# A change to a kernel

A Trainium2 kernel in raw Bass. Each change is traced through the code before it is run; then its result is given, and at the end why.

## The inputs

From the reference program:

~~~python
D_MODEL = 1024
BATCH = 1
SEQ = 128
DEPTH = 1
DEC_BATCH = 1
DEC_SEQ = 1024
PAST_LEN = 128
GRID_W = 64
EPS = 1e-6
NEG_INF = -1e30
NA_HEADS = 6
NA_DIM = 64
NA_WIDTH = NA_HEADS * NA_DIM
NA_ROWS = 8
NA_COLS = 16
NA_QBLOCK = 16
NA_KBLOCK = 32
RPB_ROWS = 2 * NA_ROWS - 1
RPB_COLS = 2 * NA_COLS - 1
CTX_QBLOCK = 128
ML_HEADS = 4
ML_DIM = 96
ML_WIDTH = ML_HEADS * ML_DIM
ML_CHUNK = 64
ML_FORGET_BIAS = 3.0
POOL_WINDOWS = (2, 4, 8, 16)
POOL_GROUPS = 4
POOL_DIM = 64
POOL_WIDTH = POOL_GROUPS * POOL_DIM
MIX_WIDTH = NA_WIDTH + ML_WIDTH + POOL_WIDTH
N_GATE_COLS = 4 * ML_HEADS
IN_COLS = 3 * NA_WIDTH + 4 * ML_WIDTH + N_GATE_COLS + POOL_WIDTH
N_EXPERTS = 16
N_EXPERT_GROUPS = 4
EXPERTS_PER_GROUP = N_EXPERTS // N_EXPERT_GROUPS
TOP_K = 2
D_EXPERT = 512
ADA_DIM = 6 * D_MODEL
kernel_name = 'hybrid_na_mlstm_pool_moe_diffusion_step'
~~~

The reference program's inputs, by name, type and shape:

~~~text
x_prompt: float32 [1, 128, 1024]
x_sample: float32 [1, 1024, 1024]
cache_k_attn: float32 [1, 1, 128, 6, 64]
cache_v_attn: float32 [1, 1, 128, 6, 64]
state_mlstm_C: float32 [1, 1, 2, 4, 96, 96]
state_mlstm_n: float32 [1, 1, 2, 4, 96]
state_mlstm_m: float32 [1, 1, 2, 4]
c: float32 [1, 1024]
c_ctx: float32 [1024]
w_ada: float32 [1, 1024, 6144]
b_ada: float32 [1, 6144]
norm1: float32 [1, 1024]
w_in: float32 [1, 1024, 2960]
b_in: float32 [1, 2960]
rpb: float32 [1, 6, 15, 31]
ml_norm: float32 [1, 384]
w_pool: float32 [1, 4, 64, 64]
pool_scale: float32 [1, 256]
w_out: float32 [1, 1024, 1024]
norm2: float32 [1, 1024]
w_router: float32 [1024, 16]
b_router: float32 [16]
w_gate: float32 [1, 16, 1024, 512]
w_up: float32 [1, 16, 1024, 512]
w_down: float32 [1, 16, 512, 1024]
final_norm: float32 [1024]
~~~

## The kernel

This version passes the check below. Parts that the changes do not touch are left out, as marked.

~~~python
from contextlib import ExitStack
import numpy as np
import concourse.bass as bass
from concourse import mybir
F32 = mybir.dt.float32
U32 = mybir.dt.uint32
I32 = mybir.dt.int32
ALU = mybir.AluOpType
ACT = mybir.ActivationFunctionType
AX = mybir.AxisListType
P = 128
D = 1024
KD = D // P
LAT, CTX = 1024, 128
TOK = LAT + CTX
NT = TOK // P
CTX_TILE = NT - 1
EPS = 1e-6
NEG = -1e30
BANK = 512
SB_COLUMNS = 52992
HEADS, HD = 6, 64
AW = HEADS * HD
GRID_W, ROWS = 64, 16
KROWS, KCOLS = 8, 16
# ... lines 26 to 31 stand in the diff
MW = MH * MD
MA = MD + 1
# ... lines 34 to 39 stand in the diff
C_KB, C_VB, C_OB, C_TAIL = C_QB + MW, C_QB + 2 * MW, C_QB + 3 * MW, C_QB + 4 * MW
TAIL = N_GATES + PW
NE, EG, EPG, DF = 16, 4, 4, 512
KF = DF // P
CAP = P + P // 2
EXTRA = CAP - P
REGION = TOK
SLOTS = NE * REGION
PAD = 2 * CAP
PAIRS = NE // 2
MAX_OVER = 2 * TOK // (CAP + 1)
OVERS = MAX_OVER + 1
CHUNKS_OF_REGION = REGION // CAP
class Steps:
    def __init__(self, engine, sem, n=0):
        self.engine, self.sem, self.n = engine, sem, n
    def on(self, engine):
        self.engine = engine
        return self
    def add(self, instruction):
        instruction.then_inc(self.sem, 1)
        self.n = self.n + 1
        return instruction
    def settle(self):
        self.engine.wait_ge(self.sem, self.n)
    def link(self, instruction):
        self.add(instruction)
        self.settle()
# ... lines 68 to 73 stand in the diff
        self.at += n
        self.high = max(self.high, self.at)
        assert self.at <= self.columns, (self.at, self.columns)
        if len(shape) == 2:
            a = a.rearrange("p (a b) -> p a b", a=shape[0])
        if len(shape) == 3:
            a = a.rearrange("p (a b c) -> p a b c", a=shape[0], b=shape[1])
        return a
def bc(ap, shape):
    return ap.to_broadcast(list(shape))
def program(nc, x_all, cache_k, cache_v, state_C, state_n, state_m, c_both, w_ada, b_ada, norm1, w_in, b_in,
            rpb_pad, ml_norm, w_pool, pool_scale, w_out, norm2, w_router, b_router, w_gate, w_up, w_down,
            final_norm, k_ident, k_before, k_iota, k_pad, k_sel, k_scanmask, k_reset, k_winmask, k_band, k_over_ids, k_token_ids, k_slot_fill, k_expert_rows,
            y_all, out_k, out_v, out_C, out_n, out_m):
    ctx = ExitStack()
    with ctx, nc.allow_non_contiguous_dma(reason="biases, states and modulation inputs as columns"):
        sb = ctx.enter_context(nc.sbuf_tensor("sb", [P, SB_COLUMNS], F32))
        ps = ctx.enter_context(nc.psum_tensor("ps", [P, 8 * BANK], F32))
        ar = Arena(sb, SB_COLUMNS)
        def sem(name):
            return ctx.enter_context(nc.semaphore(name))
        first_sems = []
        def first_sem(name):
            first_sems.append(nc.alloc_semaphore(name))
            return first_sems[-1]
        def bank(n, cols=BANK, at=0):
            return ps[:, n * BANK + at:n * BANK + at + cols]
        mod_rows = nc.dram_tensor("mod_rows", [2, 6 * D], F32, kind="Internal").ap()
        rpb_rows = nc.dram_tensor("rpb_rows", [HEADS * RPB_R, GRID_W, PADW], F32, kind="Internal").ap()
# ... lines 103 to 105 left out
        ident = ar.take([P])
# ... lines 107 to 115 left out
        slots_zeroed = sem("slots_zeroed")
        out_stored = sem("out_stored")
        stored = [0]
# ... lines 119 to 133 left out
        ar.at = CCP_AT
# ... lines 135 to 145 left out
        mod_stored = sem("mod_stored")
# ... lines 147 to 169 left out
        with nc.Block() as block:
            @block.sync
            def _(sp):
# ... lines 173 to 179 left out
                sp.dma_start(w_first, w_in.rearrange("(k p) n -> p k n", p=P)[:, :, C_QA:C_QA + AW]).then_inc(w_first_in, 16)
# ... lines 181 to 184 left out
            def _(act):
                st = act_steps.on(act)
                act.dma_start(ident, k_ident).then_inc(const_ready, 16)
# ... lines 188 to 200 left out
                def scaled_x(t):
                    nc.scalar.activation(x_res[:, t, :], x_res[:, t, :], ACT.Copy, scale=y0[:, t:t + 1]).then_inc(xn_act, 1)
                act.wait_ge(r_ready, 1)
                scaled_x(1)
                for t in range(NT):
                    act.wait_ge(x_turned1, t + 1)
                    nc.scalar.activation(hT[:, 0:4, t * P:(t + 1) * P], bank(2 * (t % 2)).rearrange("p (k t) -> p k t", k=4), ACT.Copy).then_inc(ht_act, 1)
# ... lines 208 to 216 left out
            def _(dve):
# ... lines 218 to 232 left out
                def parts(n):
                    dve.wait_ge(part_mm, n + 1)
                    nc.vector.tensor_copy(pm[n % 2], bank(4 + n % 2)).then_inc(part_cp, 1)
                def columns(n):
# ... lines 237 to 239 left out
                    src = bank(6)[:, 8 * n:8 * n + 8].rearrange("p (k v) -> p k v", v=2)
# ... lines 241 to 269 left out
            def _(pe):
                pe.wait_ge(const_ready, 48)
                def parts(n):
                    pe.wait_ge(ada_loaded[n], 16)
                    if n >= 2:
                        pe.wait_ge(part_cp, n - 1)
                    multiply_ada(n, bank(4 + n % 2), early[n])
# ... lines 277 to 302 left out
        def load_rows_of(rows, parts, sp, loaded):
            for row, part in zip(rows, parts[::-1]):
                sp.dma_start(row, mod_row(part)).then_inc(loaded, 16)
        ar.at = mark_h
# ... lines 307 to 310 left out
        qaT, kaT = ar.take([3, TOK]), ar.take([3, TOK + P])
        va = ar.take([NT, AW])
        after_attention_in = ar.at
        pin = ar.take([NT, PW])
        after_proj = ar.at
        wring = [ar.take([KD, AW]) for _ in range(2)]
# ... lines 317 to 325 left out
        groups = [("T", C_QA, AW), ("N", C_OB, MW), ("T", C_KA, AW), ("N", C_VA, AW), ("S", C_QB, MW), ("S", C_KB, MW),
                  ("N", C_VB, MW), ("N", C_TAIL, TAIL)]
        units = []
        for g, (kind, c0, n) in enumerate(groups):
            if kind != "N":
# ... lines 331 to 334 left out
        last_of = {g: max(i for i, u in enumerate(units) if u[0] == g) for g in range(len(groups))}
        w_loaded = [sem(f"w_loaded{s}") for s in range(2)]
        by_block = [i for i, u in enumerate(units) if groups[u[0]][0] == "S"]
        bias_loaded, shifted = sem("bias_loaded"), sem("heads_shifted")
        proj_mm, proj_evac = sem("proj_mm"), sem("proj_evac")
        sig_exp, zeros_ready = sem("sig_exp"), sem("zeros_ready")
        ring = [sb[:, RING_AT + n * KD * BANK:RING_AT + (n + 1) * KD * BANK].rearrange("p (k n) -> p k n", k=KD) for n in range(2)]
        mrow = sb[:, MROW_AT:MROW_AT + 4 * D]
        nrow = pin.rearrange("p t n -> p (t n)")[:, 0:D]
        mrow_in = sem("mod_bias_in")
        pm = block_of
        REST = len(BLOCKS) - EARLY
        EVERY = 4
        U_BANKS = 6
        def parts_after(i):
            n, r = divmod(i - (EVERY - 1), EVERY)
# ... lines 351 to 356 stand in the diff
            def _(sp):
                src = w_in.rearrange("(k p) n -> p k n", p=P)
                sp.dma_start(mln, bass.AP(ml_norm.tensor, 0, [[0, P], [1, MW]])).then_inc(bias_loaded, 16)
                sp.dma_start(bias_a, b_in[0:2 * AW].rearrange("(b p) -> p b", p=P)).then_inc(bias_loaded, 16)
                sp.dma_start(bias_b, b_in[C_QB:C_QB + 2 * MW].rearrange("(b p) -> p b", p=P)).then_inc(bias_loaded, 16)
                for c0, at in ofs.items():
                    n = TAIL if c0 == C_TAIL else MW
                    sp.dma_start(bias_row[:, at:at + n], bass.AP(b_in.tensor, c0, [[0, P], [1, n]])).then_inc(bias_loaded, 16)
                def load_ada(n):
                    b = BLOCKS[EARLY + n]
                    sp.dma_start(ring[n % 2], ada_src[:, :, b * BANK:(b + 1) * BANK]).then_inc(ada_loaded[n % 2], 16)
                def load_group(g):
                    _, c0, n = groups[g]
                    sp.dma_start(wring[g % 2][:, :, 0:n], src[:, :, c0:c0 + n]).then_inc(w_loaded[g % 2], 16)
                sp.dma_start(nrow[0:2], bass.AP(norm2.tensor, 0, [[0, 2], [1, D]])).then_inc(mrow_in, 16)
                sp.dma_start(mrow[0:2], bass.AP(b_ada.tensor, 2 * D, [[0, 2], [1, 4 * D]])).then_inc(mrow_in, 16)
                load_ada(0)
# ... lines 374 to 380 stand in the diff
                        sp.wait_ge(part_mm, EARLY + n + 1)
                        load_ada(n + 2)
                    for g in range(3, len(groups)):
                        if last_of[g - 2] == i:
                            sp.wait_ge(proj_mm, i + 1)
                            load_group(g)
# ... lines 387 to 393 stand in the diff
                for i, (g, b, m, t0, tn) in enumerate(units):
                    if g not in seen:
                        seen.add(g)
                        if g == 0:
                            pe.wait_ge(w_first_in, 16)
                        else:
                            pe.wait_ge(w_loaded[g % 2], 16 * ((g + 1) // 2))
                    if i >= U_BANKS:
                        pe.wait_ge(proj_evac, i - U_BANKS + 1)
                    w = wring[g % 2] if g else w_first
# ... lines 404 to 410 left out
                    last.then_inc(proj_mm, 1)
# ... lines 412 to 422 left out
            @block.gpsimd
            def _(pool):
                nc.gpsimd.memset(zero_tile, 0.0).then_inc(zeros_ready, 1)
                nc.gpsimd.memset(gi, 0.0).then_inc(zeros_ready, 1)
                nc.gpsimd.memset(gf, 0.0).then_inc(zeros_ready, 1)
                pool.wait_ge(zeros_ready, 3)
                pool.dma_start(slot_info.rearrange("(p c) o -> p (c o)", p=P), k_slot_fill).then_inc(slots_zeroed, 16)
# ... lines 430 to 436 stand in the diff
            def _(act):
                act.wait_ge(proj_evac, last_of[1] + 1)
                nc.scalar.activation(og, og, ACT.Exp, scale=-1.0).then_inc(sig_exp, 1)
                for n, i in enumerate(by_block):
                    g, b, _, t0, tn = units[i]
                    dst = qbT if groups[g][1] == C_QB else kbT
                    act.wait_ge(proj_evac, i + 1)
                    for row, h, to, rows in HEAD_PIECES[b]:
                        ins = nc.scalar.activation(dst[to:to + rows, h, t0:t0 + tn], block_of[n % 2][row:row + rows, 0:tn], ACT.Copy)
                    ins.then_inc(shifted, 1)
            @block.vector
            def _(dve):
# ... lines 449 to 452 left out
                for i, (g, b, m, t0, tn) in enumerate(units):
                    dve.wait_ge(proj_mm, i + 1)
                    c0 = groups[g][1]
                    p = bank(i % U_BANKS)
                    if groups[g][0] != "N":
# ... lines 458 to 460 left out
                        else:
                            col = (0 if c0 == C_QB else MW // P) + b
                            bias = bias_b[:, col:col + 1]
                            scale = float(MD) ** -0.5 if c0 == C_QB else 1.0
                        if groups[g][0] == "T":
                            dst = qaT if c0 == C_QA else kaT
                            ins = nc.vector.tensor_scalar(dst[:, b, t0:t0 + tn], p[:, 0:tn], bias, scale, ALU.add, ALU.mult)
                        else:
                            n = by_block.index(i)
                            if n >= 2:
                                dve.wait_ge(shifted, n - 1)
                            ins = nc.vector.tensor_scalar(block_of[n % 2][:, 0:tn], p[:, 0:tn], bias, scale, ALU.add, ALU.mult)
                    else:
                        row = bias_row[:, ofs[c0]:ofs[c0] + m]
                        if c0 == C_VA:
                            ins = nc.vector.tensor_tensor(va[:, b, :], p[:, 0:m], row, ALU.add)
                        elif c0 == C_VB:
                            if b == 0:
                                dve.wait_ge(zeros_ready, 4)
                            ins = nc.vector.tensor_tensor(vb[:, b, :, 0:MD], p[:, 0:m].rearrange("p (h d) -> p h d", h=MH),
                                                          row.rearrange("p (h d) -> p h d", h=MH), ALU.add)
                        elif c0 == C_OB:
                            ins = nc.vector.tensor_tensor(og[:, b, :], p[:, 0:m], row, ALU.add)
                        else:
# ... lines 485 to 489 left out
                            ins = nc.vector.tensor_tensor(pin[:, b, :], p[:, N_GATES:TAIL], row[:, N_GATES:TAIL], ALU.add)
                    ins.then_inc(proj_evac, 1)
# ... lines 492 to 498 left out
                    if n is not None:
                        dve.wait_ge(mod_mm, EARLY + n + 1)
                        at = (BLOCKS[EARLY + n] - EARLY) * BANK
                        row = mrow[0:2, at:at + BANK]
                        nc.vector.tensor_tensor(row, row, bank(7)[0:2], ALU.add).then_inc(mod_evac, 1)
                        if n == REST - 1:
                            dve.wait_ge(mod_evac, REST)
                            row = mrow[0:2, 2 * D:3 * D]
                            nc.vector.scalar_tensor_tensor(out=row, in0=row, scalar=1.0, in1=nrow[0:2], op0=ALU.add, op1=ALU.mult).then_inc(mod_ready, 1)
                    if last_of[1] < i <= last_of[1] + NT:
                        o = og[:, i - last_of[1] - 1, :]
                        if i == last_of[1] + 1:
                            dve.wait_ge(sig_exp, 1)
                        st.link(nc.vector.tensor_scalar(o, o, 1.0, None, ALU.add))
                        st.link(nc.vector.reciprocal(o, o))
                        st.link(nc.vector.tensor_tensor(o, o, mln, ALU.mult))
# ... lines 515 to 608 stand in the diff
            for t in range(NT):
                for h in (2 * j, 2 * j + 1):
                    if t == CTX_TILE:
                        att.append((h, t, None, 0, 0))
                    elif 2 * t in LOCALS:
# ... lines 614 to 654 stand in the diff
                    pair = [(HD * n, 2 * n) + att[2 * p + n] for n in range(2)]
                    if pair[0][4] is None:
                        for row, base, h, t, _, _, _ in pair:
                            nc.tensor.matmul(bank(base)[:, 0:P], qaT[row:row + HD, h // 2, t * P:(t + 1) * P], kaT[row:row + HD, h // 2, LAT:TOK],
                                             start=True, stop=True).then_inc(s_mm, 1)
                        return
                    for row, base, h, t, r0, _, _ in pair:
                        nc.tensor.matmul(bank(base), qaT[row:row + HD, h // 2, t * P:(t + 1) * P],
                                         kaT[row:row + HD, h // 2, r0 * GRID_W:r0 * GRID_W + BANK], start=True, stop=True)
                    for row, base, h, t, r0, rows, _ in pair:
                        if rows * GRID_W > BANK:
                            tail = r0 * GRID_W + BANK
                            k = kaT[row:row + HD, h // 2, tail:tail + P]
                            k = bass.AP(k.tensor, k.offset, [list(k.ap[0]), [TOK - tail, 2], [1, P]])
                            out = bank(base + 1)[:, 0:2 * P].rearrange("p (n k) -> p n k", n=2)
                        else:
                            k, out = kaT[row:row + HD, h // 2, TOK:TOK + P], bank(base + 1)[:, 0:P]
                        nc.tensor.matmul(out, qaT[row:row + HD, h // 2, t * P:(t + 1) * P], k, start=True, stop=True).then_inc(s_mm, 1)
# ... lines 673 to 682 left out
                def weigh(i):
# ... lines 684 to 694 left out
                    nc.tensor.matmul(out, pt[i % 2][:, n, :], v, start=(n == 0), stop=True).then_inc(pv_mm, 1)
# ... lines 696 to 706 left out
            def _(act):
                def exps(i):
# ... lines 709 to 712 left out
                    nc.scalar.activation(pr[i % 2][:, 0:n + P], sc[i % 2][:, 0:n + P], ACT.Exp, bias=stat[:, i, 1:2],
                                         accum_out=stat[:, i, 2:3]).then_inc(probs, 1)
                def copy_turned(i):
# ... lines 716 to 719 left out
                    nc.scalar.activation(pt[i % 2][:, 0:c, :], bank(4)[:, 0:c * P].rearrange("p (j t) -> p j t", j=c), ACT.Copy).then_inc(p_cp_act, 1)
                exps(0)
                exps(1)
                for i in range(len(att)):
                    copy_turned(i)
                    if i + 2 < len(att):
                        exps(i + 2)
# ... lines 727 to 735 stand in the diff
                    if t == 0:
                        dve.wait_ge(tab_ready, h + 1)
                    dve.wait_ge(s_mm, i + 1)
                    if i >= 2:
                        dve.wait_ge(probs, i - 1)
                    base = 2 * (i % 2) * BANK
                    m = stat[:, i, 0:1]
                    if n:
                        ins = nc.vector.tensor_tensor_reduce(
                            out=sc[i % 2][:, 0:n], in0=ps[:, base:base + n],
                            in1=tab[h % 4][:, slot:slot + nrows, :].rearrange("p s k -> p (s k)"), scale=1.0, scalar=-3e38,
                            op0=ALU.add, op1=ALU.max, accum_out=stat[:, i, 3:4])
                        st.link(ins)
                        nc.vector.tensor_scalar(sc[i % 2][:, n:n + P], ps[:, base + n:base + n + P], 0.0, stat[:, i, 3:4],
                                                ALU.add, ALU.max, accum_out=m).then_inc(s_read, 1)
                    else:
                        nc.vector.tensor_scalar(sc[i % 2][:, 0:P], ps[:, base:base + P], 0.0, None,
                                                ALU.add, ALU.max, accum_out=m).then_inc(s_read, 1)
                    dve.wait_ge(s_read, i + 1)
                    nc.vector.tensor_scalar(stat[:, i, 1:2], m, -1.0, None, ALU.mult).then_inc(negmax, 1)
                def copy_turned(i):
# ... lines 757 to 760 left out
                    if n > 4:
                        nc.vector.tensor_copy(pt[i % 2][:, 4:n, :], bank(5)[:, 0:(n - 4) * P].rearrange("p (j t) -> p j t", j=n - 4)).then_inc(p_cp_dve, 1)
                def normalise(i):
# ... lines 764 to 767 left out
                    nc.vector.tensor_scalar(mix[:, t, h * HD:(h + 1) * HD], bank(6 + i % 2)[:, 0:HD], stat[:, i, 3:4], None, ALU.mult).then_inc(att_out, 1)
# ... lines 769 to 777 left out
        ar.at = after_mlstm_in
# ... lines 779 to 784 left out
        ar_top.at = ar.columns - 8 * TOK - NT * MW
        ar.columns = ar_top.at
# ... lines 787 to 795 left out
        with nc.Block() as block:
            @block.sync
            def _(sp):
# ... lines 799 to 804 left out
                sp.dma_start(out_m[0, :, None], mT[0:MH, TOK - 1:TOK]).then_inc(out_stored, 16)
                sp.dma_start(out_m[1, :, None], mT[32:32 + MH, LAT:LAT + 1]).then_inc(out_stored, 16)
                stored[0] += 32
                sp.wait_ge(out_stored, stored[0])
# ... lines 809 to 842 left out
            def _(act):
# ... lines 844 to 847 left out
                for h in range(MH):
                    act.wait_ge(kq_mm, h + 1)
                    nc.scalar.activation(sw[:, h], ps[:, 4 * (h % 2) * BANK:4 * (h % 2) * BANK + TOK].rearrange("p (c t) -> p c t", c=NT),
                                         ACT.Copy).then_inc(kq_cp, 1)
                for t in range(NT):
                    act.wait_ge(kn_turned, t + 1)
                    nc.scalar.activation(knat[:, t, :], bank(3 + 4 * (t % 2))[:, 0:MW], ACT.Copy).then_inc(kn_cp, 1)
# ... lines 855 to 859 left out
            def _(dve):
# ... lines 861 to 864 left out
                nc.vector.tensor_copy(giT[0:64], ps[0:64, 0:TOK]).then_inc(g_copied, 1)
                nc.vector.tensor_copy(gfT[0:64], ps[0:64, 4 * BANK:4 * BANK + TOK]).then_inc(g_copied, 1)
# ... lines 867 to 903 left out
        ar.at = keep
# ... lines 905 to 915 left out
        with nc.Block() as block:
# ... lines 917 to 946 left out
            def _(dve):
                def add(n):
# ... lines 949 to 952 left out
                    src = ps[:, 4 * (n % 2) * BANK:4 * (n % 2) * BANK + TOK].rearrange("p (c t) -> p c t", c=NT)
                    nc.vector.tensor_tensor(ew[n % 2], src, am[n % 2], ALU.add).then_inc(ew_add, 1)
# ... lines 955 to 962 left out
        ar.at = keep_s
# ... lines 964 to 986 left out
        with nc.Block() as block:
            @block.sync
            def _(sp):
                sp.dma_start(wo[0], wo_src[:, :, 0:BANK]).then_inc(wo_in[0], 16)
                sp.wait_ge(c_ctx_rdy, 2)
                for way in range(2):
                    sp.dma_start(out_C[way].rearrange("h d e -> d h e"), cctx[0:MD, MH * way:MH * way + MH, 0:MD]).then_inc(out_stored, 16)
                    sp.dma_start(out_n[way].rearrange("h d -> d h"), cctx[0:MD, MH * way:MH * way + MH, MD]).then_inc(out_stored, 16)
                stored[0] += 64
                sp.wait_ge(out_stored, stored[0])
# ... lines 997 to 1021 left out
            def _(act):
# ... lines 1023 to 1027 left out
                for i, (t, way) in enumerate(order):
                    if t != CTX_TILE:
                        act.wait_ge(sc_mm, i + 1)
                        act.wait_ge(sc_used, i - 1)
                        for h in range(MH):
                            ins = nc.scalar.activation(hn[i % 2][:, h, :], bank(3 * (i % 2) + 1)[:, h * MA:(h + 1) * MA], ACT.Copy,
                                                       scale=cols[:, t, 1, 32 * way + h:32 * way + h + 1])
                        ins.then_inc(num_rdy, 1)
# ... lines 1036 to 1078 left out
        ar.at = mark_h
        ar.columns = SB_COLUMNS
# ... lines 1081 to 1091 left out
        before, iota, pad_id = ar.take([P]), ar.take([P]), ar.take([2])
# ... lines 1093 to 1107 left out
        ar.at = mark_h
# ... lines 1109 to 1111 left out
        rank, oh1, oh2, tmp, both, upto, sl, far = (ar.take([NEt]) for _ in range(8))
# ... lines 1113 to 1127 left out
        ar.at = start_h
# ... lines 1129 to 1133 left out
        ar.at = after_rows
# ... lines 1135 to 1155 left out
        X_BUF, X_COL = (0, 2, 1), (0, P, CAP + EXTRA)
# ... lines 1157 to 1189 left out
        with nc.Block() as block:
            @block.sync
            def _(sp):
# ... lines 1193 to 1198 left out
                for row, part in ((scale_row, 4), (shift_row, 3)):
                    sp.dma_start(row, mod_row(part)).then_inc(rows_in, 16)
# ... lines 1201 to 1203 left out
                sp.dma_start(iota, bass.AP(k_iota.tensor, 0, [[0, P], [1, P]])).then_inc(r_in, 16)
                sp.dma_start(pad_id, k_pad).then_inc(r_in, 16)
                sp.dma_start(brr, bass.AP(b_router.tensor, 0, [[0, P], [1, NE]])).then_inc(r_in, 16)
                sp.dma_start(oids, bass.AP(k_over_ids.tensor, 0, [[0, P], [1, OVERS]])).then_inc(r_in, 16)
                sp.dma_start(tok_f, k_token_ids).then_inc(r_in, 16)
                sp.dma_start(expert_rows, bass.AP(k_expert_rows.tensor, 0, [[0, P], [NE, 3], [1, NE]])).then_inc(r_in, 16)
# ... lines 1210 to 1228 left out
                sp.dma_start(fn, bass.AP(final_norm.tensor, 0, [[0, P], [1, D]])).then_inc(f_in, 16)
# ... lines 1230 to 1245 left out
            def _(pool):
# ... lines 1247 to 1254 left out
                def gather(n):
# ... lines 1256 to 1258 left out
                    pool.indirect_dma_start(xs[X_BUF[which]], None, h2_rows, bass.IndirectOffsetOnAxis(row_ids[:, x_list(n):x_list(n) + 1], 0)).then_inc(x_ld[which], 16)
                def add_rows(q):
# ... lines 1261 to 1263 left out
                    for n, rows in enumerate(spans):
                        col = NE + PAIRS + m if n else y_list(q)
# ... lines 1266 to 1289 left out
                def over(i):
                    at = pool.value_load(over_slot[0:1, bass.ds(i, 1)], min_val=0, max_val=SLOTS - CAP)
                    pool.wait_ge(ov_done, i + 1)
                    pool.dma_start(over_info[:, 0, :], slot_info[bass.ds(at, P), :]).then_inc(ov_info, 16)
                    pool.dma_start(over_info[0:EXTRA, 1, :], slot_info[bass.ds(at + P, EXTRA), :]).then_inc(ov_info, 16)
                    pool.wait_ge(ov_idx, i + 1)
                    pool.sem_inc(ov_go, 1)
                    for s, n in ((0, P), (1, EXTRA)):
                        pool.indirect_dma_start(xs[s][0:n], None, h2_rows, bass.IndirectOffsetOnAxis(over_ids[0:n, s:s + 1], 0)).then_inc(x_ld[s], 16)
                    pool.wait_ge(y_out, i + 3 * PAIRS + 1)
                    pool.sem_inc(ov_go, 1)
                    pool.indirect_dma_start(moe_sum, bass.IndirectOffsetOnAxis(over_ids[:, 0:1], 0), yo[0], None, compute_op=ALU.add).then_inc(y_added, 16)
# ... lines 1302 to 1311 left out
            def _(pe):
# ... lines 1313 to 1362 left out
                nc.tensor.matmul(ps[:, CNT:CNT + NE], ones, upto.rearrange("p (e t) -> p e t", e=NE)[:, :, NT - 1], start=True, stop=True).then_inc(pos_mm, 1)
# ... lines 1364 to 1371 left out
                nc.tensor.matmul(ps[0:EXTRA, REST:REST + PAIRS], ident[:, P - EXTRA:P], ids_f[:, NE:LISTS], start=True, stop=True).then_inc(rest_mm, 1)
# ... lines 1373 to 1460 left out
            def _(act):
                def mix_cols(t):
# ... lines 1463 to 1465 left out
                    for half in range(2):
                        ins = nc.scalar.activation(mt[t % 2][:, 4 * half:4 * half + 4, :], bank(half).rearrange("p (k t) -> p k t", k=4), ACT.Copy)
                    ins.then_inc(o_cp, 1)
# ... lines 1469 to 1475 left out
                def h2_cols(t):
# ... lines 1477 to 1479 left out
                    for half in range(2):
                        ins = nc.scalar.activation(h2T[t % 2][:, 4 * half:4 * half + 4, :], bank(2 + half).rearrange("p (k t) -> p k t", k=4), ACT.Copy)
                    ins.then_inc(h_cp, 1)
# ... lines 1483 to 1502 left out
                def copy_x(n):
# ... lines 1504 to 1507 left out
                    for half in range(2):
                        ins = nc.scalar.activation(xT[:, 4 * half:4 * half + 4, X_COL[which]:X_COL[which] + P],
                                                   bank(6 + half).rearrange("p (k t) -> p k t", k=4), ACT.Copy)
                    ins.then_inc(x_cp, 1)
# ... lines 1512 to 1523 left out
                def over(i):
# ... lines 1525 to 1527 left out
                    nc.scalar.activation(xT[:, :, P:CAP], bank(4).rearrange("p (k t) -> p k t", k=KD), ACT.Copy).then_inc(x_cp, 1)
# ... lines 1529 to 1534 left out
            def _(dve):
# ... lines 1536 to 1604 left out
                v.tensor_tensor_scan(upto, restart, both, 0.0, ALU.mult, ALU.add).then_inc(both_rdy, 1)
# ... lines 1606 to 1645 left out
                v.tensor_copy(row_ids[0:EXTRA, LISTS:TILES], ps[0:EXTRA, REST:REST + PAIRS]).then_inc(rest_cp, 1)
# ... lines 1647 to 1684 left out
                def outputs(q):
                    m, which = divmod(q, 3)
                    col = y_list(q)
# ... lines 1688 to 1691 left out
                    for half in range(2):
                        hs = slice(half * BANK, (half + 1) * BANK)
                        ins = v.scalar_tensor_tensor(out=yo[which][:, hs], in0=bank((2, 4, 2)[which] + half), scalar=row_gate[:, col:col + 1], in1=g2_of[:, hs],
# ... lines 1695 to 1697 left out
                    ins.then_inc(y_out, 1)
# ... lines 1699 to 1708 left out
                def over(i):
# ... lines 1710 to 1723 left out
                    for half in range(2):
                        hs = slice(half * BANK, (half + 1) * BANK)
                        ins = v.scalar_tensor_tensor(out=yo[0][:, hs], in0=bank(2 + half), scalar=over_info[:, 0, 1:2], in1=g2_of[:, hs], op0=ALU.mult, op1=ALU.mult)
                        ins.then_inc(ov_dve, 1)
# ... lines 1728 to 1731 left out
                    for half in range(2):
                        hs = slice(half * BANK, (half + 1) * BANK)
                        ins = v.scalar_tensor_tensor(out=yo[1][0:EXTRA, hs], in0=bank(4 + half)[0:EXTRA], scalar=over_info[0:EXTRA, 1, 1:2], in1=g2_of[0:EXTRA, hs],
                                                     op0=ALU.mult, op1=ALU.mult)
                    ins.then_inc(y_out, 1)
                over_chunks(dve, over)
        ya = sb[:, moe_w:moe_w + NT * D].rearrange("p (t d) -> p t d", t=NT)
        ar.at = start_h
# ... lines 1740 to 1745 left out
        with nc.Block() as block:
            @block.sync
            def _(sp):
# ... lines 1749 to 1754 left out
                sp.wait_ge(out_stored, stored[0])
# ... lines 1756 to 1778 left out
def expert_rows():
    e = np.arange(NE)
    return REGION * e, P * e, (NE + e // 2) * P + EXTRA * (e % 2) - P - P * e
def constants():
    f = np.float32
    ident = np.eye(P, dtype=f)
    before = np.triu(np.ones((P, P), f), 1) - 1
    pad = TOK + np.arange(P, dtype=f)
    sel = np.zeros((P, 8, P), f)
# ... lines 1788 to 1790 left out
    s, t = np.arange(P)[:, None], np.arange(P)[None, :]
    scanmask = np.stack([np.where(s <= t, 0, NEG), np.where(s >= t, 0, NEG)]).astype(f)
    reset = np.ones((64, TOK), f)
    reset[:32, 0::P] = 0
    reset[32:, P - 1::P] = 0
    q = np.arange(GRID_W)
    start = np.clip(q - KCOLS // 2, 0, GRID_W - KCOLS)[:, None]
    k = np.arange(GRID_W)[None, :]
    window = np.where((k >= start) & (k < start + KCOLS), 0, NEG).astype(f)
    winmask = np.tile(window[None, :, None, :], (2, 1, TAB_SLOTS, 1))
    winmask[0, :, EDGE_SLOTS + 8:, :] = NEG
# ... lines 1802 to 1825 stand in the diff
    import concourse.bacc as bacc
    from concourse.bass_utils import run_bass_kernel_spmd as run
    a = {k: np.ascontiguousarray(v) for k, v in inputs.items()}
    ins = {
        "x_all": np.concatenate([a["x_sample"].reshape(LAT, D), a["x_prompt"].reshape(CTX, D)]),
        "cache_k": a["cache_k_attn"].reshape(CTX, AW), "cache_v": a["cache_v_attn"].reshape(CTX, AW),
        "state_C": a["state_mlstm_C"].reshape(2, MH, MD, MD), "state_n": a["state_mlstm_n"].reshape(2, MH, MD),
        "state_m": a["state_mlstm_m"].reshape(2, MH), "c_both": np.stack([a["c"].reshape(D), a["c_ctx"].reshape(D)]),
        "w_ada": a["w_ada"].reshape(D, 6 * D), "b_ada": a["b_ada"].reshape(6 * D), "norm1": a["norm1"].reshape(D),
        "w_in": a["w_in"].reshape(D, -1), "b_in": a["b_in"].reshape(-1),
        "rpb_pad": np.pad(a["rpb"].reshape(HEADS, RPB_R, RPB_C), ((0, 0), (0, 0), (GRID_W - KCOLS, GRID_W - KCOLS))),
        "ml_norm": a["ml_norm"].reshape(MW), "w_pool": a["w_pool"].reshape(PG, PD, PD), "pool_scale": a["pool_scale"].reshape(PW),
        "w_out": a["w_out"].reshape(D, D), "norm2": a["norm2"].reshape(D), "w_router": a["w_router"], "b_router": a["b_router"],
        "w_gate": a["w_gate"].reshape(NE, D, DF), "w_up": a["w_up"].reshape(NE, D, DF), "w_down": a["w_down"].reshape(NE, DF, D),
        "final_norm": a["final_norm"], **constants(),
    }
    outs = {"y_all": (TOK, D), "out_k": (CTX, AW), "out_v": (CTX, AW), "out_C": (2, MH, MD, MD), "out_n": (2, MH, MD), "out_m": (2, MH)}
    nc = bacc.Bacc("TRN2", target_bir_lowering=False, num_devices=1)
    aps = {k: nc.dram_tensor("in_" + k, v.shape, F32, kind="ExternalInput").ap() for k, v in ins.items()}
    aps |= {k: nc.dram_tensor(k, s, F32, kind="ExternalOutput").ap() for k, s in outs.items()}
    program(nc, **aps)
    r = run(nc, [{"in_" + k: v for k, v in ins.items()}], core_ids=[0]).results[0]
# ... lines 1848 to 1851 left out
~~~

## The check

Each version is built for the chip and then run in the instruction-level simulator with its race detector on. The run must end, and the outputs must be finite and agree with the reference within bounds. A version can fail by a data race, a semaphore race, a deadlock, NaN or inf, wrong values, a read of memory that it has not written, or a refusal by the build. The simulator fills memory that was never written with NaN and refuses most reads of bytes that still belong to an earlier tile.

## Change 1, to the kernel above

~~~diff
--- before.py
+++ after.py
@@ -26,6 +26,7 @@
 EDGE_SLOTS = 14
 INNER_ROWS = 10
 TAB_SLOTS = EDGE_SLOTS + INNER_ROWS
+SW_ = INNER_ROWS * GRID_W + P
 RPB_R, RPB_C = 15, 31
 PADW = 2 * GRID_W - 1
 MH, MD = 4, 96
@@ -34,6 +35,8 @@
 PG, PD = 4, 64
 PW = PG * PD
 WINDOWS = (2, 4, 8, 16)
+HALO = max(WINDOWS) // 2
+WIDE = P + 2 * HALO
 N_GATES = 16
 C_QA, C_KA, C_VA = 0, AW, 2 * AW
 C_QB = 3 * AW
@@ -68,6 +71,9 @@
 class Arena:
     def __init__(self, tensor, columns):
         self.tensor, self.columns, self.at, self.high = tensor, columns, 0, 0
+    def put(self, at):
+        self.at = at
+        return self
     def take(self, shape, rows=P):
         n = int(np.prod(shape))
         a = self.tensor[0:rows, self.at:self.at + n]
@@ -351,6 +357,35 @@
             return n if r == 0 and 0 <= n < REST else None
         def sums_after(i):
             return parts_after(i - 2)
+        late = after_proj + len(wring) * KD * AW
+        end_free = SB_COLUMNS - NT * MW
+        HALF_RING = KD * AW
+        def place(at, shape):
+            return Arena(sb, SB_COLUMNS).put(at).take(shape)
+        band = place(after_proj, [PG * 4, WIDE])
+        pr = [place(after_proj + n * SW_, [SW_]) for n in range(2)]
+        pt = [place(after_proj + n, [SW_ // P, P]) for n in (2 * SW_, HALF_RING + TAB_SLOTS * GRID_W)]
+        ck, cv = (place(after_proj + 3 * SW_ + n * AW, [AW]) for n in range(2))
+        pT = place(after_proj + HALF_RING, [2, TOK])
+        kc_nat = place(after_proj + HALF_RING + 2 * TOK, [AW])
+        stat = place(after_proj + HALF_RING + 2 * TOK + AW, [HEADS * NT, 4])
+        winmask = place(late, [TAB_SLOTS, GRID_W])
+        wp = place(late + TAB_SLOTS * GRID_W, [2, PD])
+        ps_row = place(late + TAB_SLOTS * GRID_W + 2 * PD, [PW])
+        tab1_at = late + TAB_SLOTS * GRID_W + 2 * PD + PW
+        tab = [place(n, [TAB_SLOTS, GRID_W]) for n in (end_free - TAB_SLOTS * GRID_W, tab1_at, tab1_at + TAB_SLOTS * GRID_W, after_proj + HALF_RING)]
+        BIAS_AT = late + D + MW + 12 + 2 * BANK
+        assert 2 * PG * 2 * WIDE <= 3 * SW_ and 3 * SW_ + 2 * AW <= HALF_RING and tab1_at <= BIAS_AT
+        assert 2 * TOK + AW + HEADS * NT * 4 <= HALF_RING and TAB_SLOTS * GRID_W + SW_ <= 2 * TOK
+        assert tab1_at + 2 * TAB_SLOTS * GRID_W <= end_free - TAB_SLOTS * GRID_W >= ar.at
+        att_in, tab_in = sem("att_in"), [sem(f"tab_in{n}") for n in range(4)]
+        pool_in, rpb_spread = sem("pool_in"), sem("rpb_spread")
+        def load_table(sp, h):
+            for half in range(2):
+                for s0, n, dr in ((0, EDGE_SLOTS, 1 - half), (EDGE_SLOTS, INNER_ROWS, 3 - half)):
+                    src = bass.AP(rpb_rows.tensor, (h * RPB_R + dr) * GRID_W * PADW + GRID_W - 1,
+                                  [[PADW - 1, GRID_W], [GRID_W * PADW, n], [1, GRID_W]])
+                    sp.dma_start(tab[h % 4][GRID_W * half:GRID_W * (half + 1), s0:s0 + n, :], src).then_inc(tab_in[h % 4], 16)
         assert last_of[3] > EVERY * REST + 2 and CCP_AT + KD * 32 <= after_mlstm_in - 2 * NT * 64
         with nc.Block() as block:
             @block.sync
@@ -374,7 +409,7 @@
                 load_group(1)
                 load_ada(1)
                 load_group(2)
-                sp.dma_start(rpb_rows, bass.AP(rpb_pad.tensor, 0, [[PADW, HEADS * RPB_R], [0, GRID_W], [1, PADW]])).then_inc(mod_stored, 16)
+                sp.dma_start(rpb_rows, bass.AP(rpb_pad.tensor, 0, [[PADW, HEADS * RPB_R], [0, GRID_W], [1, PADW]])).then_inc(rpb_spread, 16)
                 for i in range(len(units)):
                     n = parts_after(i)
                     if n is not None and n + 2 < REST:
@@ -387,7 +422,20 @@
                     if sums_after(i) == REST - 1:
                         sp.wait_ge(mod_ready, EARLY + 1)
                         sp.dma_start(mod_rows[:, 2 * D:6 * D], mrow[0:2]).then_inc(mod_stored, 16)
-                sp.wait_ge(mod_stored, 32)
+                sp.wait_ge(mod_stored, 16)
+                sp.wait_ge(rpb_spread, 16)
+                sp.wait_ge(slots_zeroed, 16 * (1 + 2 * PAD // P))
+                sp.wait_ge(proj_evac, last_of[5] + 1)
+                sp.wait_ge(shifted, len(by_block))
+                load_table(sp, 0)
+                sp.dma_start(winmask, k_winmask).then_inc(att_in, 16)
+                for n in range(2):
+                    sp.dma_start(wp[PD * n:PD * (n + 1)], w_pool[n::2].rearrange("g c e -> c g e")).then_inc(pool_in, 16)
+                sp.dma_start(ps_row, bass.AP(pool_scale.tensor, 0, [[0, P], [1, PW]])).then_inc(pool_in, 16)
+                sp.wait_ge(proj_mm, last_of[6] + 1)
+                sp.dma_start(band, k_band).then_inc(pool_in, 16)
+                sp.dma_start(ck, cache_k).then_inc(att_in, 16)
+                sp.dma_start(cv, cache_v).then_inc(att_in, 16)
             @block.tensor
             def _(pe):
                 seen = set()
@@ -430,7 +478,7 @@
                 for j in range(TOK // P, (TOK + PAD) // P):
                     pool.dma_start(moe_sum[j * P:(j + 1) * P, :], zero_tile).then_inc(slots_zeroed, 16)
                     pool.dma_start(h2_rows[j * P:(j + 1) * P, :], zero_tile).then_inc(slots_zeroed, 16)
-                pool.wait_ge(mod_stored, 32)
+                pool.wait_ge(mod_stored, 16)
                 nc.gpsimd.memset(vb, 1.0).then_inc(zeros_ready, 1)
                 pool.wait_ge(slots_zeroed, 16 * (1 + 2 * PAD // P))
             @block.scalar
@@ -515,94 +563,82 @@
         ar.at = start_h
         mix = ar.take([NT, D])
         ar.at = after_proj
-        mark = ar.at
-        band = ar.take([PG * 6, P])
-        wp = ar.take([PG, PD])
-        ps_row = ar.take([PW])
-        pT = [ar.take([PG, P]) for _ in range(2)]
-        att_low = ar.at
-        ck, cv = ar.take([AW]), ar.take([AW])
-        kc_nat = ar.take([AW])
-        winmask = ar.take([TAB_SLOTS, GRID_W])
-        tab = [ar.take([TAB_SLOTS, GRID_W])]
-        att_high = ar.at
-        att_in, tab_in = sem("att_in"), [sem(f"tab_in{n}") for n in range(4)]
-        def load_table(sp, h):
-            for half in range(2):
-                for s0, n, dr in ((0, EDGE_SLOTS, 1 - half), (EDGE_SLOTS, INNER_ROWS, 3 - half)):
-                    src = bass.AP(rpb_rows.tensor, (h * RPB_R + dr) * GRID_W * PADW + GRID_W - 1,
-                                  [[PADW - 1, GRID_W], [GRID_W * PADW, n], [1, GRID_W]])
-                    sp.dma_start(tab[h % 4][GRID_W * half:GRID_W * (half + 1), s0:s0 + n, :], src).then_inc(tab_in[h % 4], 16)
-        pool_in, pool_mm, pool_cp, pool_y, pool_out = (sem("pool_in"), sem("pool_mm"), sem("pool_cp"), sem("pool_y"), sem("pool_out"))
-        def band_terms(t):
-            if t == CTX_TILE:
-                return [(t, 3)]
-            terms = [(t, 1 if t == 0 else 2 if t == CTX_TILE - 1 else 0)]
-            if t > 0:
-                terms.append((t - 1, 4))
-            if t < CTX_TILE - 1:
-                terms.append((t + 1, 5))
-            return terms
+        pool_mm, pool_cp, pool_y, pool_out, zeroed = (sem(n) for n in ("pool_mm", "pool_cp", "pool_y", "pool_out", "pool_zeroed"))
+        ck_turned, ck_ready, tab_ready = sem("ck_turned"), sem("ck_ready"), sem("tab_ready")
+        ZEROED = (0, 3, 1, 4)
+        zeros = pT[:, 1, 0:BANK]
+        def masked(h):
+            nc.gpsimd.tensor_tensor(tab[h % 4], tab[h % 4], winmask, ALU.add).then_inc(tab_ready, 1)
+        def span_of(s):
+            if s == CTX_TILE:
+                return [(LAT, TOK, HALO, 3)]
+            lo, hi = max(0, s * P - HALO), min(LAT, (s + 1) * P + HALO)
+            kind = 1 if s == 0 else 2 if s == CTX_TILE - 1 else 0
+            cuts = [lo] + [c for c in range(BANK, LAT, BANK) if lo < c < hi] + [hi]
+            return [(a, b, a - s * P + HALO, kind) for a, b in zip(cuts, cuts[1:])]
         with nc.Block() as block:
             @block.sync
             def _(sp):
-                sp.dma_start(band, k_band).then_inc(pool_in, 16)
-                sp.dma_start(wp[0:PD], w_pool.rearrange("g c e -> c g e")).then_inc(pool_in, 16)
-                sp.dma_start(ps_row, bass.AP(pool_scale.tensor, 0, [[0, P], [1, PW]])).then_inc(pool_in, 16)
-                sp.dma_start(ck, cache_k).then_inc(att_in, 16)
-                sp.dma_start(cv, cache_v).then_inc(att_in, 16)
-                sp.dma_start(winmask, k_winmask).then_inc(att_in, 16)
-                load_table(sp, 0)
+                sp.dma_start(out_v, va[:, CTX_TILE, :]).then_inc(out_stored, 16)
+                for h in (1, 2):
+                    load_table(sp, h)
             @block.gpsimd
             def _(pool):
                 nc.clear_and_free_semaphores(first_sems)
+                pool.wait_ge(att_in, 48)
+                for h in range(2):
+                    pool.wait_ge(tab_in[h], 64)
+                    masked(h)
             @block.tensor
             def _(pe):
-                pe.wait_ge(pool_in, 48)
-                for t in range(NT + 1):
-                    if t < NT:
-                        if t >= 2:
-                            pe.wait_ge(pool_cp, t - 1)
+                pe.wait_ge(att_in, 48)
+                for j in range(3):
+                    nc.tensor.transpose(bank(6)[:, j * P:(j + 1) * P], ck[:, j * P:(j + 1) * P], ident)
+                for j in range(3):
+                    last = nc.tensor.transpose(bank(7)[:, j * P:(j + 1) * P], kaT[:, j, LAT:TOK], ident)
+                last.then_inc(ck_turned, 1)
+                pe.wait_ge(pool_in, 64)
+                for s in range(NT):
+                    if s == 0:
+                        pe.wait_ge(zeroed, 1)
+                        for n in ZEROED:
+                            nc.tensor.matmul(bank(n), ident, zeros, start=True, stop=False)
+                    for a, b, at, kind in span_of(s):
                         for g in range(PG):
-                            terms = band_terms(t)
-                            for n, (s, b) in enumerate(terms):
-                                last = nc.tensor.matmul(bank(t % 2)[0:PD, g * P:(g + 1) * P], pin[:, s, g * PD:(g + 1) * PD],
-                                                        band[:, g * 6 + b, :], start=(n == 0), stop=(n == len(terms) - 1))
+                            row = PD * (g % 2)
+                            col = 3 * (g // 2) * BANK
+                            last = nc.tensor.matmul(ps[row:row + PD, col + a:col + b], pin[:, s, g * PD:(g + 1) * PD], band[:, g * 4 + kind, at:at + b - a],
+                                                    start=(s == CTX_TILE), stop=(s, b) in ((4, BANK), (7, LAT), (8, TOK)))
+                    if s in (4, 7, 8):
                         last.then_inc(pool_mm, 1)
-                    if t >= 1:
-                        u = t - 1
-                        pe.wait_ge(pool_cp, u + 1)
-                        if u >= 2:
-                            pe.wait_ge(pool_out, u - 1)
-                        for g in range(PG):
-                            last = nc.tensor.matmul(bank(2 + u % 2)[:, g * PD:(g + 1) * PD], pT[u % 2][0:PD, g, :],
-                                                    wp[0:PD, g, :], start=True, stop=True)
-                        last.then_inc(pool_y, 1)
+                for t in range(NT):
+                    pe.wait_ge(pool_cp, 2 * (t // 4 + 1))
+                    if t < 2:
+                        pe.wait_ge(ck_ready, 2)
+                    else:
+                        pe.wait_ge(pool_out, t - 1)
+                    for g in range(PG):
+                        row = slice(PD * (g % 2), PD * (g % 2) + PD)
+                        last = nc.tensor.matmul(bank(6 + t % 2)[:, g * PD:(g + 1) * PD], pT[row, g // 2, t * P:(t + 1) * P],
+                                                wp[row, g // 2, :], start=True, stop=True)
+                    last.then_inc(pool_y, 1)
             @block.scalar
             def _(act):
-                for t in range(NT):
-                    act.wait_ge(pool_mm, t + 1)
-                    if t >= 2:
-                        act.wait_ge(pool_y, t - 1)
-                    nc.scalar.activation(pT[t % 2][0:PD], bank(t % 2)[0:PD].rearrange("p (g t) -> p g t", g=PG),
-                                         ACT.Copy).then_inc(pool_cp, 1)
+                for j in range(3):
+                    act.wait_ge(pool_mm, j + 1)
+                    cs_ = slice(j * BANK, min((j + 1) * BANK, TOK))
+                    for gp in range(2):
+                        nc.scalar.activation(pT[:, gp, cs_], ps[:, 3 * gp * BANK + cs_.start:3 * gp * BANK + cs_.stop], ACT.Copy).then_inc(pool_cp, 1)
             @block.vector
             def _(dve):
+                nc.vector.memset(zeros, 0.0).then_inc(zeroed, 1)
+                dve.wait_ge(ck_turned, 1)
+                nc.vector.tensor_copy(kaT[:, :, TOK:TOK + P], bank(6)[:, 0:3 * P].rearrange("p (j t) -> p j t", j=3)).then_inc(ck_ready, 1)
+                nc.vector.tensor_copy(kc_nat, bank(7)[:, 0:3 * P]).then_inc(ck_ready, 1)
                 for t in range(NT):
                     dve.wait_ge(pool_y, t + 1)
-                    nc.vector.tensor_tensor(mix[:, t, AW + MW:D], bank(2 + t % 2)[:, 0:PW], ps_row, ALU.mult).then_inc(pool_out, 1)
-        ar.at = mark
-        ar.at = after_attention_in
-        SW_ = INNER_ROWS * GRID_W + P
-        sc = [ar.take([SW_]) for _ in range(2)]
-        ar.at = after_proj
-        tab += [ar.take([TAB_SLOTS, GRID_W])]
-        pr = [ar.take([SW_]) for _ in range(2)]
-        pt = [ar.take([SW_ // P, P]) for _ in range(2)]
-        assert ar.at <= att_low
-        ar.at = att_high
-        tab += [ar.take([TAB_SLOTS, GRID_W]) for _ in range(2)]
-        stat = ar.take([HEADS * NT, 4])
+                    nc.vector.tensor_tensor(mix[:, t, AW + MW:D], bank(6 + t % 2)[:, 0:PW], ps_row, ALU.mult).then_inc(pool_out, 1)
+        sc = [place(after_attention_in + n * SW_, [SW_]) for n in range(2)]
         LOCALS = {0: (0, 8, 6), 2: (0, 8, 4), 12: (8, 8, 2), 14: (8, 8, 0)}
         att = []
         for j in range(HEADS // 2):
@@ -614,41 +650,28 @@
                         att.append((h, t) + LOCALS[2 * t])
                     else:
                         att.append((h, t, 2 * t - 4, INNER_ROWS, EDGE_SLOTS))
-        ck_turned, ck_ready, tab_ready = sem("ck_turned"), sem("ck_ready"), sem("tab_ready")
         s_mm, s_read, negmax, probs, p_turned, p_cp_act, p_cp_dve, pv_mm, att_out = (sem(n) for n in (
             "score_mm", "score_read", "negmax", "probs", "probs_turned", "pt_copied_act", "pt_copied_dve", "pv_mm", "att_out"))
         with nc.Block() as block:
             @block.sync
             def _(sp):
-                sp.dma_start(out_v, va[:, CTX_TILE, :]).then_inc(out_stored, 16)
-                stored[0] += 16
-                for h in range(1, 4):
-                    load_table(sp, h)
-                sp.wait_ge(ck_ready, 2)
+                load_table(sp, 3)
                 sp.dma_start(out_k, kc_nat).then_inc(out_stored, 16)
-                stored[0] += 16
+                stored[0] += 32
                 sp.wait_ge(s_read, 2 * NT)
                 for h in range(4, HEADS):
                     load_table(sp, h)
             @block.gpsimd
             def _(pool):
-                pool.wait_ge(att_in, 48)
-                for h in range(HEADS):
+                for h in range(2, HEADS):
                     pool.wait_ge(tab_in[h % 4], 64 * (h // 4 + 1))
-                    nc.gpsimd.tensor_tensor(tab[h % 4], tab[h % 4], winmask, ALU.add).then_inc(tab_ready, 1)
+                    masked(h)
             def keys(n):
                 return n[3] * GRID_W
             def dve_copies(n):
                 return n // (2 * NT) * 2 * (NT - 1) + min(n % (2 * NT), 2 * (NT - 1))
             @block.tensor
             def _(pe):
-                pe.wait_ge(att_in, 48)
-                for j in range(3):
-                    last = nc.tensor.transpose(bank(0)[:, j * P:(j + 1) * P], ck[:, j * P:(j + 1) * P], ident)
-                for j in range(3):
-                    last = nc.tensor.transpose(bank(2)[:, j * P:(j + 1) * P], kaT[:, j, LAT:TOK], ident)
-                last.then_inc(ck_turned, 1)
-                pe.wait_ge(ck_ready, 2)
                 def score(p):
                     if p:
                         pe.wait_ge(s_read, 2 * p)
@@ -727,9 +750,6 @@
             @block.vector
             def _(dve):
                 st = dve_steps.on(dve)
-                dve.wait_ge(ck_turned, 1)
-                nc.vector.tensor_copy(kaT[:, :, TOK:TOK + P], bank(0)[:, 0:3 * P].rearrange("p (j t) -> p j t", j=3)).then_inc(ck_ready, 1)
-                nc.vector.tensor_copy(kc_nat, bank(2)[:, 0:3 * P]).then_inc(ck_ready, 1)
                 def bias_and_max(i):
                     h, t, r0, nrows, slot = att[i]
                     n = keys(att[i])
@@ -1802,24 +1822,21 @@
     winmask[1, :, EDGE_SLOTS, :] = NEG
     winmask[1, :, EDGE_SLOTS + 9, :] = NEG
     winmask = winmask.reshape(P, TAB_SLOTS, GRID_W)
-    band = np.zeros((PG, 6, P, P), f)
+    band = np.zeros((PG, 4, P, WIDE), f)
     for g, w in enumerate(WINDOWS):
-        for b, (lo_end, hi_end) in enumerate(((False, False), (True, False), (False, True), (True, True))):
-            for tt in range(P):
-                lo, hi = tt - w // 2, tt - w // 2 + w
-                n_lo, n_hi = max(lo, 0) if lo_end else lo, min(hi, P) if hi_end else hi
-                band[g, b, max(lo, 0):min(hi, P), tt] = f(1) / f(n_hi - n_lo)
-                band[g, b, tt, tt] -= 1
-                if b == 0:
-                    if lo < 0:
-                        band[g, 4, P + lo:P, tt] = f(1) / f(w)
-                    if hi > P:
-                        band[g, 5, 0:hi - P, tt] = f(1) / f(w)
+        for n, length in ((0, LAT), (3, CTX)):
+            whole = np.zeros((length, length + 2 * HALO), f)
+            for tt in range(length):
+                lo, hi = max(tt - w // 2, 0), min(tt - w // 2 + w, length)
+                whole[lo:hi, HALO + tt] = f(1) / f(hi - lo)
+                whole[tt, HALO + tt] -= 1
+            for b, s0 in ((0, 1), (1, 0), (2, length // P - 1)) if n == 0 else ((3, 0),):
+                band[g, b] = whole[s0 * P:(s0 + 1) * P, s0 * P:s0 * P + WIDE]
     e, r = np.divmod(np.arange(SLOTS), REGION)
     fill = np.zeros((SLOTS, 2), f)
     fill[:, 0] = TOK + CAP * (e % 2) + r % CAP
     return {"k_ident": ident, "k_before": before, "k_iota": np.arange(P, dtype=f), "k_pad": np.stack([pad, -pad], 1), "k_sel": sel, "k_scanmask": np.ascontiguousarray(scanmask.transpose(1, 0, 2)), "k_reset": reset,
-            "k_winmask": winmask, "k_band": np.ascontiguousarray(band.reshape(PG * 6, P, P).transpose(1, 0, 2)), "k_over_ids": np.arange(OVERS, dtype=f),
+            "k_winmask": winmask, "k_band": np.ascontiguousarray(band.reshape(PG * 4, P, WIDE).transpose(1, 0, 2)), "k_over_ids": np.arange(OVERS, dtype=f),
             "k_token_ids": np.arange(TOK, dtype=f).reshape(NT, P).T.copy(),
             "k_slot_fill": fill.reshape(P, SLOTS * 2 // P), "k_expert_rows": np.stack(expert_rows()).astype(f)}
 def kernel(**inputs):
~~~

### Trace

1. Hunks in order.
 - Constants `SW_` = 768, `HALO` = 8, `WIDE` = 144; `Arena.put`.
 - Before the projection block: fixed places for band, pr, pt, ck, cv, pT, kc_nat, stat, winmask, wp, ps_row and tab; semaphores att_in, tab_in, pool_in, rpb_spread; `load_table` moved up.
 - The rpb spread DMA increments rpb_spread instead of mod_stored.
 - SP gets a new tail of waits and early loads.
 - Pool waits for mod_stored 16.
 - The pooling block is rebuilt: banks 0 to 5 accumulate, banks 6 and 7 carry cache turns and then y; two tables are masked there.
 - The attention block loses the cache turns and the loads of heads 1 and 2.
 - `constants` builds a band of 4 kinds by 144 columns.

2. Space and the asserts. HALF_RING = 8*384 = 3072. Band takes 16*144 = 2304 = 3*768, so the first assert holds with equality, and ck plus cv end at 3072. The upper half holds 2304+384+216 = 2904. tab[3] plus pt[1] take 1536+768 = 2304. The table offset is 1536+128+256 = 1920 past `late`, against BIAS_AT at 2444. Whether `end_free - 1536 >= ar.at` holds rests on hidden allocations. It is an explicit guard on tab[0], and nothing printed contradicts it.

3. Do the early loads overwrite projection data? Units are 9 per group, so last_of[1] = 17, last_of[3] = 35, last_of[5] = 53, last_of[6] = 62 and last_of[7] = 71. `wring[g % 2]` gives slot 0 to groups 2, 4 and 6. Band, ck and cv lie in slot 0 and load after `sp.wait_ge(proj_mm, last_of[6] + 1)`, which is 63; group 7 uses slot 1. pT, kc_nat and stat lie in slot 1 and are first written in the next block.

4. What lies from `late` to BIAS_AT? The declarations are left out, but the expression D + MW + 12 + 2*BANK fits zero_tile, mln, the column biases and block_of. Zero-tile readers: 1 + 2*3 = 7 DMAs on slots_zeroed, and the SP wait is 16*(1+6) = 112, the full count. mln is last read at i = 26, with linked steps, before evacuation 54. bias_b is last read at unit 53, covered by proj_evac 54. ScalarE's reads of block_of end at shifted 18, which is `len(by_block)`. The ada parts end near i = 33, ahead of the mod store.

5. Semaphore counts. Formerly mod_stored took 16 from rpb and 16 from the mod rows and was waited at 32. Now mod_stored 16 and rpb_spread 16 each have one printed producer. `load_table(sp, 0)` reads rpb_rows after the rpb_spread wait, and Pool's vb memset still follows the mrow store. att_in is winmask, ck, cv = 48. pool_in is 2 wp + ps_row + band = 64. tab_in[0] is 4*16 = 64. All match the waits. Each is waited at its full total, so partial DMA increments cannot satisfy one. SP's waits in the projection block depend on no later SP load: group 7 is issued inside the loop, so no cycle appears.

6. Pooling spans. s=0: tokens 0..136 at band column 8, kind 1. s=3: 376..512 at 0 and 512..520 at 136, ending at 144. s=4: 504..512 at 0 and 512..648 at 8. s=7: 888..1024 at 0, kind 2. s=8: 1024..1152 at 8, kind 3. Pair 0 uses banks 0, 1, 2 and pair 1 uses banks 3, 4, 5; no piece crosses a bank.

7. Do accumulations start cleanly? DVE memsets `zeros`, PE waits for zeroed 1, and four start=True matmuls fill banks 0, 3, 1, 4 over 128 partitions, setting every bit. Later latent matmuls have start=False and add. The context tile starts in banks 2 and 5; groups 0 and 1 write separate quadrants there, so neither clears the other's bits. The stop flag covers only the last piece, but the Trainium skill's PSUM page says last_mm has no observable effect on hardware.

8. Evacuation. pool_mm increments after s=4, 7 and 8. At 1, banks 0 and 3 are final and PE continues in banks 1 and 4. At 2 it continues in banks 2 and 5. ScalarE thus never shares a bank with PE. The zero source pT[:,1,0:512] is overwritten only after pool_mm 1, later than the zero matmuls in PE order. pool_cp reaches 2, 4, 6, and PE waits 2 for t=0..3, 4 for t=4..7 and 6 for t=8.

9. Banks 6 and 7. The transposes raise ck_turned and DVE copies both out; PE waits for ck_ready 2 before t=0 and t=1. At t=2 it waits for pool_out 1, and at t=8 for pool_out 7, so the bank's former reader is finished. kaT's copied columns TOK..TOK+P are disjoint from the LAT..TOK columns being transposed.

10. Second-stage row tiles. Groups 0 and 2 use `pT[0:64]`, groups 1 and 3 use `pT[64:128]`, and all write one bank over 128 partitions. Is this a collision? The skill's PSUM page says different row tiles must not write one bank × quadrant at once and that software must separate them. No semaphore separates g=0 from g=1. These are four same-queue matmuls to disjoint columns, and the TensorE page states that matmuls start and end in program order. The values are therefore right in an ordered simulation. On the chip the overlap is a real hazard. Whether the race detector models overlap between two matmuls of one engine is not printed, so this stays the main open risk.

11. Operand values. wp rows 64n hold groups n and n+2, matching `g % 2` and `g // 2`. Band kind 0 takes rows 128..255 and padded columns 128..271, that is tokens 120..263, as span_of expects. The widest window needs at most 8 outside columns, which HALO covers. Clipping at 0 and `length` matches the old kinds 1, 2 and 3.

12. Attention. Tables 0 and 1 are masked after att_in 48 and tab_in 64; tables 2 to 5 in the next block, with order and tab_ready counts unchanged. tab[3] and pt[1] overwrite pT only after the block ends. Heads 4 and 5 reload slots 0 and 1 after s_read 18. kc_nat is at after_proj + 5376, exactly its old offset (3072+256+256+1024+768), so later reuse against the out_k DMA is unaltered. The out_stored total is still 32, credited once.

13. Weighing. Aliases, counts and bit state close on printed lines. The riskiest new access is the row-tile alternation into bank 6 + t%2; only TensorE's program order, with disjoint columns, covers it, and a detector that models row tiles would report a bank conflict. The hidden space assert is a smaller risk. The forecast leans narrowly to a pass, with B as the alternative.

Verdict before the run: it passes the check (chance of passing: 60 in 100).

### Result

The version failed with a data race.

~~~text
PsumBankConflict: PSUM bank conflict (core 0): PE WRITE(ps) and the earlier PE WRITE(ps) both use PSUM bank 6, partitions 0-31, and nothing orders them: the earlier instruction is PE instruction #823 and engine PE is only synchronized with PE instructions through #806. PSUM collision: two Tensor Engine matmuls from different row tiles (stationary operands at SBUF partitions 0 and 64, tiling mode 64x128) write the same PSUM bank quadrant (partitions 0-127 and 0-127) without ordering. The PE array runs different row tiles of one tiling mode concurrently; on trn2 this is NRT error 1004 (PSUM_COLLISION) at 4 or more fp32 columns per matmul and silently wrong sums at 1-2 columns.
Prior Instruction I-1699 :  PE Matmult wait:S[ck_ready]>=2 out=[dt.float32@ps_set+3072:[[4096, 128], [1, 64]]] in=[dt.float32@sb_set+44084:[[52992, 64], [1, 64]], dt.float32@sb_set+39476:[[52992, 64], [1, 128]]] start_tensor_calc=True stop_tensor_calc=True tile_size=(64, 128) tile_position=(0, 0) 
Current Instruction I-1700 :  PE Matmult out=[dt.float32@ps_set+3136:[[4096, 128], [1, 64]]] in=[dt.float32@sb_set+3435572:[[52992, 64], [1, 64]], dt.float32@sb_set+3430964:[[52992, 64], [1, 128]]] start_tensor_calc=True stop_tensor_calc=True tile_size=(64, 128) tile_position=(64, 0) 
~~~

## Trying a fix

Step 10 of the trace found this: I-1699 (g=0, `tile_position=(0, 0)`, offset 3072) and I-1700 (g=1, `(64, 0)`, offset 3136) share bank 6 unordered. Each row tile needs its own bank, 6 + g % 2, reused only after `pool_out`.

~~~diff
--- before.py
+++ after.py
@@ -614,13 +614,14 @@
                 for t in range(NT):
                     pe.wait_ge(pool_cp, 2 * (t // 4 + 1))
-                    if t < 2:
+                    if t == 0:
                         pe.wait_ge(ck_ready, 2)
                     else:
-                        pe.wait_ge(pool_out, t - 1)
+                        pe.wait_ge(pool_out, t)
                     for g in range(PG):
                         row = slice(PD * (g % 2), PD * (g % 2) + PD)
-                        last = nc.tensor.matmul(bank(6 + t % 2)[:, g * PD:(g + 1) * PD], pT[row, g // 2, t * P:(t + 1) * P],
+                        last = nc.tensor.matmul(bank(6 + g % 2)[:, g * PD:(g + 1) * PD], pT[row, g // 2, t * P:(t + 1) * P],
                                                 wp[row, g // 2, :], start=True, stop=True)
-                    last.then_inc(pool_y, 1)
+                        if g >= 2:
+                            last.then_inc(pool_y, 1)
             @block.scalar
             def _(act):
@@ -637,6 +638,10 @@
                 nc.vector.tensor_copy(kc_nat, bank(7)[:, 0:3 * P]).then_inc(ck_ready, 1)
                 for t in range(NT):
-                    dve.wait_ge(pool_y, t + 1)
-                    nc.vector.tensor_tensor(mix[:, t, AW + MW:D], bank(6 + t % 2)[:, 0:PW], ps_row, ALU.mult).then_inc(pool_out, 1)
+                    dve.wait_ge(pool_y, 2 * (t + 1))
+                    for n in range(2):
+                        out, y, scale = (a.rearrange("p (q r d) -> p q r d", q=2, r=2)[:, :, n, :]
+                                         for a in (mix[:, t, AW + MW:D], bank(6 + n)[:, 0:PW], ps_row))
+                        ins = nc.vector.tensor_tensor(out, y, scale, ALU.mult)
+                    ins.then_inc(pool_out, 1)
         sc = [place(after_attention_in + n * SW_, [SW_]) for n in range(2)]
         LOCALS = {0: (0, 8, 6), 2: (0, 8, 4), 12: (8, 8, 2), 14: (8, 8, 0)}
~~~

From the y matmuls, bank 6 now receives only row tile 0 and bank 7 only row tile 64. `pool_y` rises once per row tile, so the count 2 * (t + 1) covers both; `pool_out` t frees both banks before the next tile. The new risks are the strided views and one increment covering two Vector instructions. No space total changes. A fault in the attention block, which the first run never reached, could still show. Chance of passing: 80 in 100.

The patched version passed the check.

The passing run confirms that one bank per row tile answers the conflict; the patched version was not run on a chip. The patch cures the fault. It gives up the overlap of one tile's y matmuls with VectorE's read of the tile before, since `pe.wait_ge(pool_out, t)` holds both banks back. Raising `pool_y` for each row tile was not tested alone, so its need is not proven. The printed lines show no other place to mend.

## Why change 1 failed

The rule that decides is the PSUM page's: matmuls from different row tiles of one tiling mode may not write one bank × quadrant at once, whatever their columns, and software must order them. Before the change, `pT[u % 2][0:PD, g, :]` and `wp[0:PD, g, :]` kept every group on a single row tile.

A chip would be harmed: the page reports its collision error at widths that these matmuls exceed. This kernel was not run on a chip.

The trace in hindsight. Step 10 found the right pair and rightly called the overlap a real hazard on the chip, but it left the verdict open and leaned on this: "These are four same-queue matmuls to disjoint columns, and the TensorE page states that matmuls start and end in program order." That sentence is true, but it gives no separation. The same TensorE page has matmuls of different row tiles running concurrently, about 4 ns apart at the start. Ordered starts and ends therefore still leave them overlapping, and the PSUM rule that the step had itself cited already decided the case.

The printed line `row = slice(PD * (g % 2), PD * (g % 2) + PD)` beside a bank chosen by `t % 2` alone shows the fault. Attention's `score` alternates row tiles too, but gives them separate banks through `(HD * n, 2 * n)`.

Step 13 made the error by naming program order with disjoint columns as cover and forecasting a pass, against step 10's own finding. Step 4 has a small slip: of the seven DMAs on slots_zeroed only six read zero_tile, since the first copies `k_slot_fill`; the full count of 112 is right. Step 3 has another: `pT` and `kc_nat` are first written in the next block, but `stat` only in the attention block after it, which is still later than the last use of the ring.

To carry over. When a change spreads the contraction of small matmuls over several row tiles, such as partitions 0 to 63 and 64 to 127 here, check that matmuls from different row tiles of one tiling mode with nothing ordering them write different PSUM banks or quadrants; disjoint columns and PE program order do not separate them.
